# A change to a kernel

A Trainium2 kernel in raw Bass. Each change is traced through the code before it is run; then its result is given, and at the end why.

## The inputs

From the reference program:

~~~python
D_MODEL = 2048
BATCH = 1
SEQ = 256
DEPTH = 1
N_MEM = 256
MLA_HEADS = 16
QK_NOPE_DIM = 128
QK_ROPE_DIM = 64
V_HEAD_DIM = 128
KV_LORA_RANK = 512
QK_HEAD_DIM = QK_NOPE_DIM + QK_ROPE_DIM
SOFTMAX_SCALE = QK_HEAD_DIM ** -0.5
ROPE_THETA = 10000.0
Q_BLOCK = 128
LRU_WIDTH = D_MODEL
LRU_BLOCKS = 16
LRU_BLOCK_DIM = LRU_WIDTH // LRU_BLOCKS
LRU_CONV_WIDTH = 4
LRU_C = 8.0
X_HEADS = 4
X_HEAD_DIM = 128
D_FF = 5632
FFN_CONV_WIDTH = 3
EPS = 1e-6
Q_COLS = MLA_HEADS * QK_HEAD_DIM
IN_SIZES = (Q_COLS, KV_LORA_RANK, QK_ROPE_DIM, LRU_WIDTH, LRU_WIDTH, D_MODEL, D_MODEL)
IN_COLS = sum(IN_SIZES)
IN_SPLIT_IDX = tuple(int(v) for v in np.cumsum(IN_SIZES)[:-1])
kernel_name = "hybrid_mla_rglru_gated_merge_layer"
~~~

The reference program's inputs, by name, type and shape:

~~~text
x: float32 [1, 256, 2048]
mem: float32 [1, 256, 2048]
positions: int32 [1, 256]
g_pre_mix: float32 [1, 2048]
g_post_mix: float32 [1, 2048]
w_in: float32 [1, 2048, 11840]
g_ckv: float32 [1, 512]
w_ukv: float32 [1, 512, 4096]
w_o_mla: float32 [1, 2048, 2048]
w_conv_lru: float32 [1, 4, 2048]
b_conv_lru: float32 [1, 2048]
w_rg: float32 [1, 16, 128, 128]
b_rg: float32 [1, 16, 128]
w_ig: float32 [1, 16, 128, 128]
b_ig: float32 [1, 16, 128]
lru_lambda: float32 [1, 2048]
w_o_lru: float32 [1, 2048, 2048]
w_out: float32 [1, 2048, 2048]
g_pre_x: float32 [1, 2048]
g_post_x: float32 [1, 2048]
g_mem: float32 [1, 2048]
w_cq: float32 [1, 2048, 512]
w_ck: float32 [1, 2048, 512]
w_cv: float32 [1, 2048, 512]
w_co: float32 [1, 512, 2048]
g_pre_ffn: float32 [1, 2048]
g_post_ffn: float32 [1, 2048]
w_up: float32 [1, 2048, 11264]
w_fconv: float32 [1, 3, 11264]
b_fconv: float32 [1, 11264]
w_down: float32 [1, 5632, 2048]
~~~

## The kernel

This version passes the check below. Parts that the changes do not touch are left out, as marked.

~~~python
from contextlib import ExitStack
import concourse.bass as bass
from concourse import mybir
F32 = mybir.dt.float32
F32R = mybir.dt.float32r
I32 = mybir.dt.int32
ALU = mybir.AluOpType
ACT = mybir.ActivationFunctionType
AX = mybir.AxisListType.X
P = 128
D = 2048
T = 256
KT = D // P
HEADS, NOPE, ROPE = 16, 128, 64
# ... lines 15 to 22 left out
SLOTS = 4
LEAD = 2
OFF_CKV = HEADS * QH
OFF_LX = OFF_CKV + RANK + ROPE
OFF_LY = OFF_LX + D
OFF_GM = OFF_LY + D
OFF_GL = OFF_GM + D
# ... lines 30 to 38 left out
TERMS = [(0, 0), (1, 0), (0, 1)]
XSCALE = 128 ** -0.5
Q_ORDER = [1, 2, 0]
NEG = -1e30
G_PRE_MIX, G_POST_MIX, G_PRE_X, G_POST_X, G_MEM, G_PRE_FFN, G_POST_FFN, B_CONV = range(0, 128, 16)
W_CONV, B_RG, B_IG, LAM, G_CKV = 128, 192, 208, 224, 240
W_F, B_F = 256, 640
class Phase:
    def __init__(self, after, trips, ends):
        self.trips, self.ends, self.n = trips, ends, len(ends)
        self.p0 = after.p_end if after else 0
        self.t0 = after.t_end if after else 0
        self.g0 = after.g_end if after else 0
        self.used, self.done, g = [], [], 0
        for e in ends:
            self.done += [g + j + 1 for j in range(e)]
            g += max(e, 1)
            self.used.append(g)
        self.steps, self.tiles = g, sum(ends)
        self.p_end = self.p0 + self.n * trips
        self.t_end = self.t0 + self.tiles * trips
        self.g_end = self.g0 + self.steps * trips
        assert self.n % SLOTS == 0
    def p(self, i, c):
        return i * self.n + self.p0 + c
    def t(self, i, j):
        return i * self.tiles + self.t0 + j
    def g(self, i, off):
        return i * self.steps + self.g0 + off
    def landed(self, i, c):
        return i * (16 * self.n // SLOTS) + 16 * ((self.p0 + c) // SLOTS + 1)
class Tally:
    def __init__(self, eng, sem):
        self.eng, self.sem, self.n, self.off = eng, sem, 0, 0
    def mark(self, ins):
        ins.then_inc(self.sem, 1)
        self.n += 1
        return ins
    def now(self):
        return self.off + self.n
    def wait(self):
        self.eng.wait_ge(self.sem, self.now())
    def link(self, ins):
        self.mark(ins)
        self.wait()
PH_A = Phase(None, 1, [0] * 7 + [1])
# ... lines 85 to 94 stand in the diff
PH_CV = Phase(PH_CQ, 1, [0, 2, 0, 2])
PH_CO = Phase(PH_CV, 1, [0] * 4)
PH_UP, PH_DN, _last = [], [], PH_CO
for _first, _count in GROUPS:
    PH_UP.append(Phase(_last, _count // 2, [0, 2, 0, 2]))
# ... lines 100 to 102 left out
def build(nc, a, out):
    def w3(ap):
        return ap.rearrange("(k p) c -> p k c", p=P)
    w_in, w_ukv, w_om, w_ol, w_out = (w3(a[n][0]) for n in ("w_in", "w_ukv", "w_o_mla", "w_o_lru", "w_out"))
# ... lines 107 to 113 left out
    with ExitStack() as ctx:
        def sb(name, shape, dt=F32):
            return ctx.enter_context(nc.sbuf_tensor(name, shape, dt))
        def sem(name):
            return ctx.enter_context(nc.semaphore(name))
        raw = sb("raw", [P, SLOTS, 2048])
        wsp = sb("wsp", [P, SLOTS, 2, 2048], F32R)
        hsp = sb("hsp", [P, KT, 2 * T], F32R)
        asp = sb("asp", [P, KT, 2 * T], F32R)
        big_a = sb("big_a", [P, KT, T])
        big_b = sb("big_b", [P, KT, T])
        scr = sb("scr", [P, 4096])
        cr = sb("cr", [P, 4, T])
# ... lines 127 to 133 left out
        st = sb("st", [P, 96])
        nst = sb("nst", [P, 4, 20])
        ps = ctx.enter_context(nc.psum_tensor("ps", [P, 8, 512], F32))
        def s(c, n=1):
            return scr[:, c * T:(c + n) * T]
        a_tok = big_a[:, :, :].rearrange("p (m k) t -> p m (k t)", m=2)
        b_tok = big_b[:, :, :].rearrange("p (m k) t -> p m (k t)", m=2)
# ... lines 141 to 151 left out
        PT = [scr[:, 2048 + 384 * e:2048 + 384 * e + 384] for e in range(2)]
        QRAW, QROPE, ROTT = s(11), s(12), s(13)
        QN = [s(14), s(15)]
        VC = scr[:, 768:1280].rearrange("p (m e d) -> p m e d", m=2, e=2)
        KC = [cur[:, e * T:(e + 1) * T] for e in range(2)]
# ... lines 157 to 163 stand in the diff
        g_res = scr[:, 4 * T:12 * T]
        junk, junk3 = ([scr[:, n * T:(n + 2) * T] for n in at] for at in ((0, 2), (12, 14)))
# ... lines 166 to 168 left out
        UR, UC = [s(0), s(1), s(4), s(5)], [s(2), s(3), s(6), s(7)]
        HID = [s(12), s(13)]
        landed = [sem(f"landed{n}") for n in range(SLOTS)]
        hi_done, lo_done, gemm_step = sem("hi_done"), sem("lo_done"), sem("gemm_step")
        cross_done, tile_out = sem("cross_done"), sem("tile_out")
        dve_self, pool_self = sem("dve_self"), sem("pool_self")
        x_in = [sem(f"x_in{n}") for n in range(8)]
        par_in, pos_in, gate_w_in, mem_in, x2_in = (
# ... lines 177 to 181 left out
        par_turned, par_ready = sem("par_turned"), sem("par_ready")
        x_sq, x_scaled, x_turned, x_hi, x_lo = (sem(n) for n in ("x_sq", "x_scaled", "x_turned", "x_hi", "x_lo"))
        ckv_mm, ckv_sq, ckv_out, ckv_scaled, ckv_turned, ckv_hi, ckv_lo = (
            sem(n) for n in ("ckv_mm", "ckv_sq", "ckv_out", "ckv_scaled", "ckv_turned", "ckv_hi", "ckv_lo"))
        var_ready, root_ready = sem("var_ready"), sem("root_ready")
        angle_ready, table_ready = sem("angle_ready"), sem("table_ready")
        rot_done, roped = sem("rot_done"), sem("roped")
# ... lines 189 to 200 stand in the diff
        g_mix_in, wo_mm, wo_sq, wo_gain = (sem(n) for n in ("g_mix_in", "wo_mm", "wo_sq", "wo_gain"))
        x2_out, x2_sq, x2_scale, x2_turned, x2_hi, x2_lo = (
            sem(n) for n in ("x2_out", "x2_sq", "x2_scale", "x2_turned", "x2_hi", "x2_lo"))
        g_x_in, co_mm, co_sq, co_gain, diag_made = (sem(n) for n in ("g_x_in", "co_mm", "co_sq", "co_gain", "diag_made"))
        x3_turned, x3_hi, x3_lo, x3_out, x3_sq, rr_mm = (
            sem(n) for n in ("x3_turned", "x3_hi", "x3_lo", "x3_out", "x3_sq", "rr_mm"))
# ... lines 207 to 222 left out
        def quarter(b):
            return slice(b * 512, (b + 1) * 512)
# ... lines 225 to 227 left out
        def load_rows(eng, rows):
            eng.wait_ge(prow_zero, 1)
            for tile, at, name in rows:
                src = a[name]
# ... lines 232 to 235 left out
                if name == "w_conv_lru":
                    src = src[0].rearrange("k (r c) -> (k r) c", c=P)
                elif name in ("b_rg", "b_ig"):
                    src = src[0]
                else:
                    src = src[0].rearrange("(r c) -> r c", c=P)
                n = src.shape[0]
                eng.dma_start(PROW[at:at + n, tile, :], src).then_inc(par_in, 16)
        def xst(h, n):
            at = 64 + 8 * h + 2 * n
            return st[:, at:at + 2]
        def col(base, m):
# ... lines 248 to 255 left out
        def rounds(eng, ph, body, first_apart=False, last_apart=False):
            first, n = int(first_apart), ph.trips - last_apart
            if first_apart:
                body(0)
            if n - first == 1:
                body(first)
            else:
                with eng.Fori(first, n) as i:
                    body(i)
            if last_apart:
                body(ph.trips - 1)
        @block.sync
        def _(sp):
            def piece(ph, i, c, k, cols, src):
                if not isinstance(i, int) or ph.p(i, c) >= SLOTS:
                    sp.wait_ge(lo_done, ph.p(i, c) - SLOTS + 1)
                slot = (ph.p0 + c) % SLOTS
                dst = raw[:, slot, 0:k * cols].rearrange("p (k c) -> p k c", k=k)
                sp.dma_start(dst, src).then_inc(landed[slot], 16)
            def wide(ph, i, c, w, col):
                h = KT // 2
                piece(ph, i, c, h, T, w[:, (c % 2) * h:(c % 2) * h + h, bass.ds(col, T)])
            def plain(ph, w, base=0):
                def body(i):
                    for c in range(4):
                        wide(ph, i, c, w, i * 512 + base + (c // 2) * T)
                rounds(sp, ph, body)
            def q_cols(ph, unit0):
                def body(i):
                    for c in range(4):
                        piece(ph, i, c, 4, 2 * QH, w_in[:, 4 * c:4 * c + 4, bass.ds(i * (2 * QH) + unit0 * 2 * QH, 2 * QH)])
# ... lines 287 to 299 left out
            sp.dma_start(invf[:, :], a["inv_freq"]).then_inc(pos_in, 16)
# ... lines 301 to 303 left out
            def ukv(i):
                for c in range(4):
# ... lines 306 to 324 stand in the diff
            plain(PH_CK, w_ck)
            plain(PH_CQ, w_cq)
            plain(PH_CV, w_cv)
            for c in range(4):
                piece(PH_CO, 0, c, 1, D, w_co[:, c:c + 1, :])
# ... lines 330 to 340 left out
            for m in range(2):
                for b in range(4):
                    sp.wait_ge(fin_out, 4 * m + b + 1)
                    cols = slice(b * 512, (b + 1) * 512)
# ... lines 345 to 347 left out
        def _(pe):
            last_in = {}
            def enter(ph, banks):
                need = max([last_in[b] + 1 for n, b in enumerate(banks)
                            if b in last_in and last_in[b] > ph.t0 + n - len(banks)] or [0])
                if need:
                    pe.wait_ge(tile_out, need)
                for n, b in enumerate(banks):
                    last_in[b] = ph.t_end - len(banks) + n
            def claim(ph, i, j, back=4):
                if not isinstance(i, int) or ph.t(i, j) >= back:
                    pe.wait_ge(tile_out, ph.t(i, j) + 1 - back)
            def arrive(ph, i, c):
                pe.wait_ge(lo_done, ph.p(i, c) + 1)
# ... lines 362 to 387 left out
            def wide_piece(ph, i, c, src, ready=None, paced=False):
                u, h = c // 2, c % 2
                arrive(ph, i, c)
                order = [(j, k) for k in range(8) for j in range(2)] if paced else [(j, k) for j in range(2) for k in range(8)]
                for j, k in order:
                    if k == 0 and h == 0:
                        claim(ph, i, 2 * u + j)
                    if ready and j == 0:
                        ready(8 * h + k)
                    f, l = h == 0 and k == 0, h == 1 and k == 7
                    feature_tile(ph, i, c, 2 * u + j, 2 * u + j, c, lambda part, _, k=k, j=j: wtile(c, part, 8, k, j * P),
                                 8 * h + k, 1, src, f, l, l or (h == 0 and j == 1 and k == 7))
            def wide_unit(ph, i, u, src, between=None, ready=None):
                for c in (2 * u, 2 * u + 1):
# ... lines 402 to 413 stand in the diff
                    pe.matmul(ps[:, 7, 0:P], ident[:, :], ident[:, :], start=True, stop=True)
            warm(11)
            pe.wait_ge(g_in0, 16)
            pe.transpose(ps[:, 4, 0:P], GROW, ident[:, :]).then_inc(g_turned, 1)
            def turn(src_tok, k, bank, col, done):
                for m in range(2):
                    mm = pe.transpose(ps[:, bank, col + m * P:col + (m + 1) * P], src_tok[:, m, k * P:(k + 1) * P], ident[:, :])
                mm.then_inc(done, 1)
# ... lines 422 to 496 left out
            def attention(u, between):
# ... lines 498 to 531 left out
                mm.then_inc(pv_done, 1)
            pe.wait_ge(tile_out, PH_Q0.t_end)
# ... lines 534 to 550 stand in the diff
                    if c != 2:
                        return
                    pe.wait_ge(gate_w_in, i * 32 + 32)
                    for e in range(2):
                        pe.wait_ge(conv_done, i * 2 + e + 1)
                        if not isinstance(i, int) or i:
                            pe.wait_ge(gates_act, i * 4)
                        for g in range(2):
                            mm = pe.matmul(ps[:, 4 + e, g * T:(g + 1) * T], GW[:, g, e, :], XC[e], start=True, stop=True)
                        mm.then_inc(gates_mm, 1)
                wide_unit(PH_LRU, i, 0, hsp)
# ... lines 562 to 602 stand in the diff
                    if k % 4 == 0:
                        pe.wait_ge(x2_out, k // 2 + 2)
# ... lines 605 to 748 left out
        def _(act):
            load_x(act, 1)
            def root(n, out_, in_, scale=1.0):
                act.wait_ge(var_ready, n)
                act.activation(out_, in_, ACT.Sqrt, scale=scale).then_inc(root_ready, 1)
            def hi(ph, i, c):
                p0 = ph.p0 + c
                if isinstance(i, int) and ph.p(i, c) >= PIECES:
                    return
                if c >= SLOTS and c - SLOTS < ph.n:
                    act.wait_ge(gemm_step, ph.g(i, ph.used[c - SLOTS]))
                elif not isinstance(i, int) or ph.g(i, 0) > 0:
                    act.wait_ge(gemm_step, ph.g(i, 0))
                act.wait_ge(landed[p0 % SLOTS], ph.landed(i, c))
                n = piece_size(ph, c)
                act.activation(wsp[:, p0 % SLOTS, 0, 0:n], raw[:, p0 % SLOTS, 0:n], ACT.Copy).then_inc(hi_done, 1)
            def cross(ph, i, j, slot=None, bank=None, scaled=None):
                slot = j % 4 if slot is None else slot
                bank = j % 4 if bank is None else bank
                act.wait_ge(gemm_step, ph.g(i, ph.done[j]))
                if not isinstance(i, int) or ph.t(i, j) >= 3:
                    act.wait_ge(tile_out, ph.t(i, j) - 2)
# ... lines 771 to 784 stand in the diff
                for m in range(2):
                    act.wait_ge(x_in[4 * m + b], 16)
                    act.activation(b_tok[:, m, quarter(b)], a_tok[:, m, quarter(b)], ACT.Square,
                                   accum_out=nst[:, 3, 4 * m + b:4 * m + b + 1]).then_inc(x_sq, 1)
# ... lines 789 to 837 left out
            def attention(u, ph, i, between):
# ... lines 839 to 843 left out
                for e in range(2):
                    act.wait_ge(neg_max, u * 2 + e + 1)
                    for q in range(2):
                        n = 2 * e + q
                        blk = PR[e][:, P * q:P * q + P * (q + 1)]
                        act.activation(blk, blk, ACT.Exp, bias=st[:, 12 + n:13 + n],
                                       accum_out=st[:, 16 + n:17 + n]).then_inc(exps_done, 1)
# ... lines 851 to 858 left out
                act.activation(asp[:, bass.ds(u * 2, 2), 0:T], ps[:, 6, :].rearrange("p (e t) -> p e t", e=2),
                               ACT.Copy).then_inc(o_hi, 1)
            def q_tiles(i, part):
                if part:
# ... lines 863 to 891 stand in the diff
                    act.activation(YY[e], YY[e], ACT.Gelu_apprx_tanh).then_inc(y_act, 1)
            def y_hi(i):
                for e in range(2):
                    act.wait_ge(hrg, i * 2 + e + 1)
                    act.activation(asp[:, bass.ds(i * 2 + e, 1), 0:T].rearrange("p a t -> p (a t)"), YY[e],
                                   ACT.Copy).then_inc(hrg_hi, 1)
            def lru(i):
# ... lines 899 to 919 left out
                if not isinstance(i, int) or i < ph.trips - 1:
                    for g, w in enumerate((w_rg, w_ig)):
                        act.dma_start(GW[:, g, :, :], w[:, bass.ds(i * 2 + 2, 2), :]).then_inc(gate_w_in, 16)
                hi(ph, i, 5)
                for e in range(2):
# ... lines 925 to 953 stand in the diff
                    act.activation(asp[:, k, 0:T], ps[:, 4 + (k // 2) % 4, (k % 2) * T:(k % 2 + 1) * T], ACT.Copy,
                                   scale=par[:, G_MEM + k:G_MEM + k + 1]).then_inc(mem_hi, 1)
            def square(out_, in_, norm, m, b):
                return act.activation(out_, in_, ACT.Square, accum_out=nst[:, norm, 4 * m + b:4 * m + b + 1])
# ... lines 958 to 964 left out
            def root2(n, norm, ms):
                root(n, nst[:, norm, 10 + ms.start:10 + ms.stop], nst[:, norm, 8 + ms.start:8 + ms.stop])
# ... lines 967 to 977 stand in the diff
            def x2_high(ks):
                for k in ks:
                    act.wait_ge(x2_turned, k - k % 2 + 2)
                    act.activation(hsp[:, k, 0:T], ps[:, 4 + (k // 2) % 4, (k % 2) * T:(k % 2 + 1) * T], ACT.Copy,
# ... lines 982 to 1115 left out
            for m in range(2):
                for b in range(4):
                    act.wait_ge(y_out, 8 * (len(GROUPS) - 1) + 4 * m + b + 1)
                    act.activation(sq_junk[:, b * 512:(b + 1) * 512], y_tok[:, m, b * 512:(b + 1) * 512], ACT.Square,
                                   accum_out=st[:, 40 + 4 * m + b:41 + 4 * m + b]).then_inc(fin_sq, 1)
                root(9 + m, st[:, 4 + m:5 + m], st[:, 2 + m:3 + m])
        @block.vector
        def _(dve):
            own = Tally(dve, dve_self)
            def lo(ph, i, c):
                p0 = ph.p0 + c
                if isinstance(i, int) and ph.p(i, c) >= PIECES:
                    return
                dve.wait_ge(hi_done, ph.p(i, c) + 1)
                n, slot = piece_size(ph, c), p0 % SLOTS
                dve.tensor_tensor(wsp[:, slot, 1, 0:n], raw[:, slot, 0:n], wsp[:, slot, 0, 0:n].bitcast(F32),
                                  ALU.subtract).then_inc(lo_done, 1)
            def add(ph, i, j, dst, slot=None, bank=None):
                slot = j % 4 if slot is None else slot
                bank = j % 4 if bank is None else bank
                dve.wait_ge(cross_done, ph.t(i, j) + 1)
                return dve.tensor_tensor(dst, ps[:, bank, 0:T], cr[:, slot, :], ALU.add)
            def tile_at(buf, m):
                return buf[:, bass.ds(m, 1), :].rearrange("p a t -> p (a t)")
            def small_rms(n, src_sem, count):
                dve.wait_ge(src_sem, count)
                dve.tensor_scalar(st[:, 2:4], st[:, 0:2], 1.0 / D, EPS, ALU.mult, ALU.add).then_inc(var_ready, 1)
                dve.wait_ge(root_ready, n)
                newton(st[:, 2:4], st[:, 4:6], st[:, 6:8], st[:, 26:28])
            def newton(v, root_, r0, r):
# ... lines 1146 to 1149 left out
                ins = dve.tensor_tensor(r, r, r0, ALU.mult)
# ... lines 1151 to 1198 left out
            for to in (0, 64):
                ins = dve.tensor_tensor(KRAW[to:to + 64, :], ps[64:P, 4, 0:T], cr[64:P, 3, :], ALU.add)
# ... lines 1201 to 1224 left out
            def rotate(n, dst, src):
# ... lines 1226 to 1228 left out
                dve.tensor_tensor(dst, dst, ROTT, ALU.add).then_inc(roped, 1)
            lo(PH_Q0, 0, 4)
            lo(PH_Q0, 0, 5)
            def q_out(ph, i):
                low, high = slice(0, 64), slice(64, P)
                moves = {1: [(low, QRAW, low), (high, QN[1], low)],
                         2: [(low, QN[1], high), (high, QRAW, high)]}
                for n, b in enumerate(Q_ORDER):
                    dve.wait_ge(cross_done, ph.t(i, n) + 1)
                    if b == 0:
                        ins = dve.tensor_tensor(QN[0], ps[:, b, 0:T], cr[:, n, :], ALU.add)
                    else:
                        for src, dst, to in moves[b]:
                            ins = dve.tensor_tensor(dst[to, :], ps[src, b, 0:T], cr[src, n, :], ALU.add)
                    ins.then_inc(tile_out, 1)
# ... lines 1244 to 1265 left out
            def attention(u, ph, i, between, per=0):
# ... lines 1267 to 1286 left out
                dve.tensor_tensor(asp[:, bass.ds(u * 2, 2), T:2 * T], ps[:, 6, :].rearrange("p (e t) -> p e t", e=2),
                                  asp[:, bass.ds(u * 2, 2), 0:T].bitcast(F32), ALU.subtract).then_inc(o_lo, 1)
            n0 = own.n
            dve.wait_ge(mask_made, 2)
# ... lines 1291 to 1323 stand in the diff
                own.n, own.off = n0, i * 8
                lo(ph, i, 2)
                lo(ph, i, 3)
                for e in range(2):
                    add(ph, i, e, XR[e]).then_inc(tile_out, 1)
# ... lines 1329 to 1332 left out
                for d in (1, 2, 3):
                    for e in range(2):
                        dve.wait_ge(dve_self, own.now() - 1 + (e if d == 3 else 0))
                        ins = dve.scalar_tensor_tensor(out=XC[e][:, d:T], in0=XR[e][:, 0:T - d],
# ... lines 1337 to 1358 left out
            def y_lo(i):
                for e in range(2):
                    dve.wait_ge(hrg_hi, i * 2 + e + 1)
                    m = asp[:, bass.ds(i * 2 + e, 1), :].rearrange("p a t -> p (a t)")
# ... lines 1363 to 1388 stand in the diff
                    dve.scalar_tensor_tensor(out=asp[:, k, T:2 * T], in0=ps[:, 4 + (k // 2) % 4, (k % 2) * T:(k % 2 + 1) * T],
                                             scalar=par[:, G_MEM + k:G_MEM + k + 1], in1=asp[:, k, 0:T].bitcast(F32),
                                             op0=ALU.mult, op1=ALU.subtract).then_inc(mem_lo, 1)
            def wo_gains(ns):
                for n in ns:
                    dve.wait_ge(wo_sq, n + 1)
                    m, cols = wo_cols(n)
                    dve.tensor_tensor(b_tok[:, m, cols], ps[:, n, :], g_res[:, cols], ALU.mult).then_inc(wo_gain, 1)
            def make_diag(norm, m):
                dve.tensor_scalar(diag[m], ident[:, :], nst[:, norm, 14 + m:15 + m], None, ALU.mult).then_inc(diag_made, 1)
# ... lines 1399 to 1406 stand in the diff
                    dve.wait_ge(mem_turned, KT)
                    wo_gains(range(4))
# ... lines 1409 to 1626 left out
        def _(pool):
# ... lines 1628 to 1639 left out
            def attention(u):
                if not isinstance(u, int):
                    pool.wait_ge(pv_done, u)
                pool.tensor_copy(cur[:, :].rearrange("p (e t) -> p e t", e=2), big_a[:, bass.ds(u * 2, 2), :]).then_inc(kv_cur, 1)
                pool.tensor_copy(scr[:, 768:1280].rearrange("p (m d) -> p m d", m=2), b_tok[:, :, bass.ds(u * T, T)]).then_inc(kv_cur, 1)
                for e in range(2):
                    pool.wait_ge(sums_inv, u * 2 + e + 1)
                    for q in range(2):
                        n = 2 * e + q
                        blk = PR[e][:, P * q:P * q + P * (q + 1)]
                        inv = st[:, 20 + n:21 + n].to_broadcast([P, P * (q + 1)])
                        pool.tensor_tensor(blk, blk, inv, ALU.mult).then_inc(probs_ready, 1)
# ... lines 1652 to 1655 left out
            n0 = own.n
# ... lines 1657 to 1661 left out
            def lru(i):
# ... lines 1663 to 1665 left out
                for e in range(2):
# ... lines 1667 to 1670 left out
                    own.mark(pool.tensor_tensor(SQT[e], SQT[e], RC[e], ALU.mult))
                    own.link(pool.tensor_scalar(RC[e], RC[e], 2.0, -1.0, ALU.mult, ALU.add))
                    pool.tensor_tensor(SQT[e], SQT[e], IG[e], ALU.mult).then_inc(lru_a, 1)
                assert own.n == n0 + 6
# ... lines 1675 to 1691 stand in the diff
                        done = i * 2 + f0 + e
                        pool.wait_ge(gelu_done, done + 1)
                        pool.wait_ge(up_conv, i * 4 + 2 * f0 + 2 + e + 1)
                        if not isinstance(i, int) or f0:
# ... lines 1696 to 1716 left out
~~~

## The check

Each version is built for the chip and then run in the instruction-level simulator with its race detector on. The run must end, and the outputs must be finite and agree with the reference within bounds. A version can fail by a data race, a semaphore race, a deadlock, NaN or inf, wrong values, a read of memory that it has not written, or a refusal by the build. The simulator fills memory that was never written with NaN and refuses most reads of bytes that still belong to an earlier tile. The race detector takes semaphore waits and drains, with what follows from them, as order. Queue order serves between TensorE's matmuls and transposes, except in the row-tile case below; on another engine it does not order a compute instruction's write after an earlier compute instruction's read, whatever the distance. It also counts as data races, when nothing orders them, two engines on one PSUM bank and 32-partition quadrant, reads included; two matmuls from different row tiles of one tiling mode into one bank and quadrant; and two Pool instructions in which different Q7 cores both read or both write the same 16 partitions, the cores being counted from each operand's start partition. A wait on an engine's compute instruction covers its earlier compute instructions. Most reads of SBUF or PSUM bytes last written under another tensor's name are refused, padding included.

## Change 1, to the kernel above

~~~diff
--- before.py
+++ after.py
@@ -85,10 +85,10 @@
 PH_Q0 = Phase(PH_A, 1, [0, 0, 0, 3])
 PH_UKV = Phase(PH_Q0, 2, [4] * 4)
 PH_Q = Phase(PH_UKV, HEADS // 2 - 1, [0, 0, 0, 3])
-PH_GM = Phase(PH_Q, 4, [0, 2, 0, 2])
-PH_OM = Phase(PH_GM, 4, [0, 2, 0, 2])
+PH_GM = Phase(PH_Q, 2, [0, 0, 0, 2] * 2)
+PH_OM = Phase(PH_GM, 2, [0, 0, 0, 2] * 2)
 PH_LRU = Phase(PH_OM, 8, [0, 2, 0, 2])
-PH_OL = Phase(PH_LRU, 8, [0, 2, 0, 2])
+PH_OL = Phase(PH_LRU, 4, [0, 0, 0, 2] * 2)
 PH_WO = Phase(PH_OL, 4, [0] * 4)
 PH_CK = Phase(PH_WO, 1, [0, 2, 0, 2])
 PH_CQ = Phase(PH_CK, 1, [0, 2, 0, 2])
@@ -157,7 +157,7 @@
         GW = cur[:, :].rearrange("p (g e j) -> p g e j", g=2, e=2)
         XR, XC, RG, IG = ([s(n), s(n + 1)] for n in (0, 2, 4, 6))
         TH, SQT, RC, YY = ([s(n), s(n + 1)] for n in (8, 10, 12, 14))
-        OL_O, OL_G = [s(0), s(1)], [s(2), s(3)]
+        OLG = [s(0, 2), s(2, 2)]
         CVT = scr[:, 0:4 * T].rearrange("p (m d) -> p m d", m=2)
         CKT = [s(12 + j) for j in range(4)]
         RR = s(11)
@@ -189,12 +189,11 @@
         scores_done, neg_max, exps_done, sums_inv, probs_ready, probs_turned, probs_copied, pv_done, o_hi, o_lo = (
             sem(n) for n in ("scores_done", "neg_max", "exps_done", "sums_inv", "probs_ready", "probs_turned",
                              "probs_copied", "pv_done", "o_hi", "o_lo"))
-        gate_done = sem("gate_done")
         conv_done, gates_mm, gates_act, lru_t, lru_root, lru_a, lru_scan, y_act, hrg, hrg_hi, hrg_lo = (
             sem(n) for n in ("conv_done", "gates_mm", "gates_act", "lru_t", "lru_root", "lru_a", "lru_scan",
                              "y_act", "hrg", "hrg_hi", "hrg_lo"))
         lru_rc = sem("lru_rc")
-        olg_sig, merged_out, m_hi, m_lo = sem("olg_sig"), sem("merged_out"), sem("m_hi"), sem("m_lo")
+        merged_out, m_turned, m_hi, m_lo = sem("merged_out"), sem("m_turned"), sem("m_hi"), sem("m_lo")
         mem_sq, mem_scaled, mem_turned, mem_hi, mem_lo = (
             sem(n) for n in ("mem_sq", "mem_scaled", "mem_turned", "mem_hi", "mem_lo"))
         rms_ready = sem("rms_ready")
@@ -306,19 +305,26 @@
                     piece(PH_UKV, i, c, RT, 512, w_ukv[:, :, bass.ds(i * 2048 + c * 512, 512)])
             rounds(sp, PH_UKV, ukv)
             q_cols(PH_Q, 1)
-            plain(PH_GM, w_in, OFF_GM)
-            plain(PH_OM, w_om)
+            def quarter_rows(ph, i, c, w, col):
+                piece(ph, i, c, 4, 512, w[:, 4 * (c % 4):4 * (c % 4) + 4, bass.ds(col, 512)])
+            def tokens(ph, w, base=0):
+                for i in range(ph.trips):
+                    for c in range(8):
+                        quarter_rows(ph, i, c, w, i * 1024 + base + (c // 4) * 512)
+            tokens(PH_GM, w_in, OFF_GM)
+            tokens(PH_OM, w_om)
             def lru(i):
                 for c in range(4):
                     wide(PH_LRU, i, c, w_in, i * T + (OFF_LX if c < 2 else OFF_LY))
             rounds(sp, PH_LRU, lru)
             def o_lru(i):
-                for c in range(4):
-                    if c < 2:
-                        wide(PH_OL, i, c, w_in, i * T + OFF_GL)
+                for c in range(8):
+                    if c < 4:
+                        quarter_rows(PH_OL, i, c, w_in, i * 512 + OFF_GL)
                     else:
-                        wide(PH_OL, i, c, w_ol, i * 2 * P)
-            rounds(sp, PH_OL, o_lru)
+                        quarter_rows(PH_OL, i, c, w_ol, i * 512)
+            for i in range(PH_OL.trips):
+                o_lru(i)
             for p in range(16):
                 k, c0 = 2 * (p % 8), (p // 8) * 1024
                 piece(PH_WO, p // 4, p % 4, 2, 1024, w_out[:, k:k + 2, c0:c0 + 1024])
@@ -402,12 +408,22 @@
                     wide_piece(ph, i, c, src, ready, paced=ready is not None)
                     if between:
                         between(c)
-            def plain(ph, src):
-                enter(ph, [0, 1, 2, 3])
-                def body(i):
-                    for u in range(2):
-                        wide_unit(ph, i, u, src)
-                rounds(pe, ph, body)
+            def rows_mm(bank, src, k, m, c, cols, first, last):
+                for t, (part, low) in enumerate(TERMS):
+                    mm = pe.matmul(ps[:, bank, :], src[:, k, low * T + m * P:low * T + (m + 1) * P], wsp[:, c, part, cols],
+                                   start=(first and t == 0), stop=(last and t == 2))
+                return mm
+            def token_piece(ph, i, c, src, banks, back=4):
+                q, j0 = c % 4, 2 * (c // 4)
+                arrive(ph, i, c)
+                for m in range(2):
+                    if q == 0:
+                        claim(ph, i, j0 + m, back)
+                    for k in range(4):
+                        mm = rows_mm(banks[j0 % 4 + m], src, 4 * q + k, m, q, slice(k * 512, (k + 1) * 512),
+                                     q == 0 and k == 0, q == 3 and k == 3)
+                    if q == 3 or m == 1:
+                        mm.then_inc(gemm_step, 1)
             pe.wait_ge(consts_made, 2)
             def warm(count):
                 for _ in range(count):
@@ -534,17 +550,20 @@
             for n, b in enumerate(Q_ORDER):
                 last_in[b] = PH_Q.t_end - 3 + n
             rounds(pe, PH_Q, lambda i: attention(i, lambda c: q_piece(PH_Q, i, c)), first_apart=True)
-            enter(PH_GM, [0, 1, 2, 3])
-            def scores_read(k):
-                if k == 7:
-                    pe.wait_ge(neg_max, HEADS)
-            attention(HEADS // 2 - 1,
-                      lambda c: wide_piece(PH_GM, 0, c, hsp, ready=scores_read if c == 2 else None))
-            with pe.Fori(1, PH_GM.trips) as i:
-                for c in range(4):
-                    wide_piece(PH_GM, i, c, hsp)
+            gm_banks = [1, 2, 0, 3]
+            attention(HEADS // 2 - 1, lambda c: token_piece(PH_GM, 0, c, hsp, gm_banks, back=3))
+            pe.wait_ge(neg_max, HEADS)
+            for c in range(4, 8):
+                token_piece(PH_GM, 0, c, hsp, gm_banks, back=3)
+            for c in range(8):
+                token_piece(PH_GM, 1, c, hsp, gm_banks)
+            for n, b in enumerate(gm_banks):
+                last_in[b] = PH_GM.t_end - 4 + n
             pe.wait_ge(o_lo, HEADS // 2)
-            plain(PH_OM, asp)
+            enter(PH_OM, [0, 1, 2, 3])
+            for i in range(PH_OM.trips):
+                for c in range(8):
+                    token_piece(PH_OM, i, c, asp, [0, 1, 2, 3])
             enter(PH_LRU, [0, 1, 2, 3])
             def lru(i):
                 def gates(c):
@@ -562,41 +581,54 @@
                 wide_unit(PH_LRU, i, 1, hsp, between=gates)
             rounds(pe, PH_LRU, lru, first_apart=True)
             enter(PH_OL, [0, 1, 2, 3])
+            def turn_merged(ks):
+                for k in ks:
+                    if k % 4 == 0:
+                        pe.wait_ge(merged_out, 2 * (k // 4) + 2)
+                    if k >= 8 and k % 2 == 0:
+                        pe.wait_ge(m_lo, k - 6)
+                    turn(a_tok, k, 4 + k // 2 % 4, (k % 2) * T, m_turned)
             def o_lru(i):
-                wide_unit(PH_OL, i, 0, hsp)
-                pe.wait_ge(hrg_lo, KT)
-                wide_unit(PH_OL, i, 1, asp)
-            rounds(pe, PH_OL, o_lru)
-            def rows_mm(bank, src, k, m, c, cols, first, last):
-                for t, (part, low) in enumerate(TERMS):
-                    mm = pe.matmul(ps[:, bank, :], src[:, k, low * T + m * P:low * T + (m + 1) * P], wsp[:, c, part, cols],
-                                   start=(first and t == 0), stop=(last and t == 2))
-                return mm
+                last = isinstance(i, int) and i == PH_OL.trips - 1
+                for c in range(8):
+                    if c == 4:
+                        pe.wait_ge(hrg_lo, KT)
+                    token_piece(PH_OL, i, c, hsp if c < 4 else asp, [0, 1, 2, 3])
+                    if last and c == 3:
+                        pe.wait_ge(gates_act, 2 * KT)
+                        turn_merged(range(8))
+                    if last and c == 5:
+                        turn_merged(range(8, 12))
+            rounds(pe, PH_OL, o_lru, first_apart=True, last_apart=True)
             def turn_mem(ks):
                 for k in ks:
+                    if k == 0:
+                        pe.wait_ge(m_lo, KT)
                     if k >= 8 and k % 2 == 0:
                         pe.wait_ge(mem_lo, k - 6)
                     turn(b_tok, k, 4 + k // 2 % 4, (k % 2) * T, mem_turned)
             for p in range(16):
                 arrive(PH_WO, p // 4, p % 4)
                 if p < 8:
-                    pe.wait_ge(m_lo, p + 1)
+                    pe.wait_ge(m_lo, 2 * p + 2)
                 if p == 8:
                     pe.wait_ge(mem_lo, KT)
-                for k in (2 * (p % 8), 2 * (p % 8) + 1):
-                    for m in range(2):
-                        if p == 0 and k == 0:
-                            pe.wait_ge(tile_out, PH_OL.t_end - 2 + 2 * m)
-                        for b in range(2):
-                            at = (k % 2) * 1024 + b * 512
-                            mm = rows_mm(4 * (p // 8) + 2 * m + b, hsp, k, m, p % 4, slice(at, at + 512), k == 0, k == KT - 1)
-                            if k == KT - 1 and (m, b) != (1, 1):
-                                mm.then_inc(wo_mm, 1)
+                pair = (2 * (p % 8), 2 * (p % 8) + 1)
+                for m, k in [(m, k) for m in range(2) for k in pair] if p == 0 else [(m, k) for k in pair for m in range(2)]:
+                    if p == 0 and k == 0:
+                        pe.wait_ge(tile_out, PH_OL.t_end - 2 + 2 * m)
+                    for b in range(2):
+                        at = (k % 2) * 1024 + b * 512
+                        mm = rows_mm(4 * (p // 8) + 2 * m + b, hsp, k, m, p % 4, slice(at, at + 512), k == 0, k == KT - 1)
+                        if k == KT - 1 and (m, b) != (1, 1):
+                            mm.then_inc(wo_mm, 1)
                 mm.then_inc(gemm_step, 1)
                 if p == 0:
+                    turn_merged(range(12, KT))
+                if p == 2:
                     pe.wait_ge(mem_scaled, 2)
                     turn_mem(range(8))
-                if p == 3:
+                if p == 5:
                     turn_mem(range(8, KT))
             def turn_x2(c):
                 for k in X2_TURNS[c]:
@@ -771,14 +803,10 @@
                 if scaled is not None:
                     act.wait_ge(up_ready, scaled)
                 act.activation(cr[:, slot, :], ps[:, bank, T:2 * T], ACT.Copy).then_inc(cross_done, 1)
-            def plain(ph):
-                def body(i):
-                    for c in range(4):
-                        hi(ph, i, c + LEAD)
-                        if c % 2:
-                            for e in range(2):
-                                cross(ph, i, c - 1 + e)
-                rounds(act, ph, body)
+            def gate(ph, i, j, bank, dst):
+                act.wait_ge(gemm_step, ph.g(i, ph.done[j]))
+                act.wait_ge(tile_out, ph.t(i, j))
+                act.activation(dst, ps[:, bank, :], ACT.Sigmoid).then_inc(tile_out, 1)
             act.wait_ge(consts_made, 1)
             act.activation(st[:, 95:96], ones[:, 0:1], ACT.Sqrt)
             for b in range(4):
@@ -863,29 +891,30 @@
                     for n, b in enumerate(Q_ORDER):
                         cross(PH_Q, i, n, slot=n, bank=b)
             rounds(act, PH_Q, lambda i: attention(i, PH_Q, i, lambda part: q_tiles(i, part)))
-            def gm_tiles(i, part):
-                for e in range(2):
-                    cross(PH_GM, i, 2 * part + e)
-                for e in range(2):
-                    act.wait_ge(tile_out, PH_GM.t(i, 2 * part + e + 1))
-                    m = big_a[:, bass.ds(i * 4 + 2 * part + e, 1), :].rearrange("p a t -> p (a t)")
-                    act.activation(m, m, ACT.Sigmoid).then_inc(gate_done, 1)
-            attention(HEADS // 2 - 1, PH_GM, 0, lambda part: gm_tiles(0, part))
+            def gm_gates(i, half):
+                for m in range(2):
+                    gate(PH_GM, i, 2 * half + m, [1, 2, 0, 3][2 * half + m], a_tok[:, m, quarter(2 * i + half)])
+            attention(HEADS // 2 - 1, PH_GM, 0, lambda part: part and gm_gates(0, 0))
             for m in range(2):
                 act.dma_start(b_tok[:, m, :], mem_tok[:, m, :]).then_inc(mem_in, 16)
             for g, w in enumerate((w_rg, w_ig)):
                 act.dma_start(GW[:, g, :, :], w[:, 0:2, :]).then_inc(gate_w_in, 16)
-            with act.Fori(1, PH_GM.trips) as i:
-                for part in range(2):
-                    hi(PH_GM, i, 2 * part + 2)
-                    hi(PH_GM, i, 2 * part + 3)
-                    gm_tiles(i, part)
-            act.wait_ge(mem_in, 32)
-            for m in range(2):
-                act.activation(scr[:, 2048:4096], b_tok[:, m, :], ACT.Square, accum_out=st[:, m:m + 1]).then_inc(mem_sq, 1)
-                act.wait_ge(mem_sq, m + 1)
-            root(3, st[:, 4:6], st[:, 2:4])
-            plain(PH_OM)
+            for c in range(4, 8):
+                hi(PH_GM, 0, c + LEAD)
+            gm_gates(0, 1)
+            for c in range(8):
+                hi(PH_GM, 1, c + LEAD)
+                if c % 4 == 3:
+                    gm_gates(1, c // 4)
+            for i in range(PH_OM.trips):
+                for c in range(8):
+                    hi(PH_OM, i, c + LEAD)
+                    if i == 0 and c < 2:
+                        act.wait_ge(mem_in, 32)
+                        act.activation(scr[:, 2048:4096], b_tok[:, c, :], ACT.Square, accum_out=st[:, c:c + 1]).then_inc(mem_sq, 1)
+                        act.wait_ge(mem_sq, c + 1)
+                    if i == 0 and c == 2:
+                        root(3, st[:, 4:6], st[:, 2:4])
             def y_gelu(i):
                 for e in range(2):
                     act.wait_ge(tile_out, PH_LRU.t(i, 0) + 3 + e)
@@ -925,29 +954,27 @@
                     cross(ph, i, 2 + e)
             rounds(act, PH_LRU, lru, first_apart=True, last_apart=True)
             y_gelu(PH_LRU.trips - 1)
-            def merged_hi(pairs):
-                for k in pairs:
-                    act.wait_ge(gemm_step, PH_OL.g(PH_OL.trips - 1, PH_OL.used[1]))
-                    act.wait_ge(merged_out, 2 * k + 2)
-                    act.activation(hsp[:, 2 * k:2 * k + 2, 0:T], big_a[:, 2 * k:2 * k + 2, :], ACT.Copy).then_inc(m_hi, 1)
+            def merged_hi(ks):
+                for k in ks:
+                    act.wait_ge(m_turned, k - k % 2 + 2)
+                    act.activation(hsp[:, k, 0:T], ps[:, 4 + k // 2 % 4, (k % 2) * T:(k % 2 + 1) * T], ACT.Copy).then_inc(m_hi, 1)
             def o_lru(i):
                 first, last = (isinstance(i, int) and i == n for n in (0, PH_OL.trips - 1))
-                for c in range(4):
+                for c in range(8):
                     hi(PH_OL, i, c + LEAD)
                     if first and c == 0:
                         y_hi(PH_LRU.trips - 1)
                         act.dma_start(g_res, a["g_post_mix"].to_broadcast([P, D])).then_inc(g_mix_in, 16)
-                    if last and c >= 2:
-                        merged_hi(range(4) if c == 2 else range(4, 7))
-                    if c % 2:
-                        for e in range(2):
-                            cross(PH_OL, i, c - 1 + e)
-                    if c == 1:
-                        for e in range(2):
-                            act.wait_ge(tile_out, PH_OL.t(i, e) + 1)
-                            act.activation(OL_G[e], OL_G[e], ACT.Sigmoid).then_inc(olg_sig, 1)
+                    if c == 3:
+                        if not first:
+                            act.wait_ge(merged_out, i * 2)
+                        for m in range(2):
+                            gate(PH_OL, i, m, m, OLG[m])
+                    if last and c == 4:
+                        merged_hi(range(8))
+                    if last and c == 6:
+                        merged_hi(range(8, 12))
             rounds(act, PH_OL, o_lru, first_apart=True, last_apart=True)
-            merged_hi([7])
             def mem_high(ks):
                 for k in ks:
                     act.wait_ge(mem_turned, k - k % 2 + 2)
@@ -967,11 +994,13 @@
             for p in range(16):
                 hi(PH_WO, p // 4, p % 4 + LEAD)
                 if p == 1:
+                    merged_hi(range(12, KT))
+                if p == 3:
                     mem_high(range(8))
+                if p == 6:
+                    mem_high(range(8, KT))
                 if p == 4:
-                    mem_high(range(8, KT))
-                if p == 5:
-                    act.wait_ge(m_lo, KT // 2)
+                    act.wait_ge(m_lo, KT)
                     act.dma_start(a_tok, x_tok).then_inc(x2_in, 16)
                 if p == 8:
                     wo_square(range(4))
@@ -1291,33 +1320,28 @@
             rounds(dve, PH_Q, lambda i: attention(i, PH_Q, i, lambda part: part and q_out(PH_Q, i), 8))
             assert own.n == n0 + 8
             own.n, own.off = n0 + 8 * PH_Q.trips, 0
-            def gm_tiles(i, part):
-                for e in range(2):
-                    add(PH_GM, i, 2 * part + e, tile_at(big_a, i * 4 + 2 * part + e)).then_inc(tile_out, 1)
-            attention(HEADS // 2 - 1, PH_GM, 0, lambda part: gm_tiles(0, part))
-            with dve.Fori(1, PH_GM.trips) as i:
-                for part in range(2):
-                    lo(PH_GM, i, 2 * part + 2)
-                    lo(PH_GM, i, 2 * part + 3)
-                    gm_tiles(i, part)
-            small_rms(3, mem_sq, 2)
-            for m in range(2):
-                dve.tensor_scalar(b_tok[:, m, :], b_tok[:, m, :], st[:, 26 + m:27 + m], None, ALU.mult).then_inc(mem_scaled, 1)
-            dve.wait_ge(gate_done, KT)
-            n0 = own.n
-            def om(i):
-                own.n, own.off = n0, i * 4
-                for c in range(4):
+            attention(HEADS // 2 - 1, PH_GM, 0, lambda part: None)
+            for c in range(4, 8):
+                lo(PH_GM, 0, c + LEAD)
+            for c in range(8):
+                lo(PH_GM, 1, c + LEAD)
+            def gated(i, half):
+                for m in range(2):
+                    j = 2 * half + m
+                    dve.wait_ge(gemm_step, PH_OM.g(i, PH_OM.done[j]))
+                    dve.wait_ge(tile_out, PH_OM.t(i, j))
+                    g = a_tok[:, m, quarter(2 * i + half)]
+                    dve.tensor_tensor(g, g, ps[:, j, :], ALU.mult).then_inc(tile_out, 1)
+            for i in range(PH_OM.trips):
+                for c in range(8):
                     lo(PH_OM, i, c + LEAD)
-                    if c % 2:
-                        for e in range(2):
-                            own.mark(add(PH_OM, i, c - 1 + e, cr[:, c - 1 + e, :]))
-                        for e in range(2):
-                            dve.wait_ge(dve_self, own.now() - 1 + e)
-                            g = tile_at(big_a, i * 4 + c - 1 + e)
-                            dve.tensor_tensor(g, g, cr[:, c - 1 + e, :], ALU.mult).then_inc(tile_out, 1)
-            rounds(dve, PH_OM, om)
-            own.n, own.off = n0 + 4 * PH_OM.trips, 0
+                    if i == 0 and c == 2:
+                        small_rms(3, mem_sq, 2)
+                    if i == 0 and c in (4, 5):
+                        m = c - 4
+                        dve.tensor_scalar(b_tok[:, m, :], b_tok[:, m, :], st[:, 26 + m:27 + m], None, ALU.mult).then_inc(mem_scaled, 1)
+                    if c % 4 == 3:
+                        gated(i, c // 4)
             n0 = own.n
             def lru(i):
                 ph = PH_LRU
@@ -1363,26 +1387,30 @@
                     dve.tensor_tensor(m[:, T:2 * T], YY[e], m[:, 0:T].bitcast(F32), ALU.subtract).then_inc(hrg_lo, 1)
             rounds(dve, PH_LRU, lru, first_apart=True)
             own.n, own.off = n0 + 8 * PH_LRU.trips, 0
-            def merged_lo(pairs):
-                for k in pairs:
-                    dve.wait_ge(m_hi, k + 1)
-                    dve.tensor_tensor(hsp[:, 2 * k:2 * k + 2, T:2 * T], big_a[:, 2 * k:2 * k + 2, :],
-                                      hsp[:, 2 * k:2 * k + 2, 0:T].bitcast(F32), ALU.subtract).then_inc(m_lo, 1)
+            def merged_lo(ks):
+                for k in ks:
+                    dve.wait_ge(m_hi, k - k % 2 + 2)
+                    dve.tensor_tensor(hsp[:, k, T:2 * T], ps[:, 4 + k // 2 % 4, (k % 2) * T:(k % 2 + 1) * T],
+                                      hsp[:, k, 0:T].bitcast(F32), ALU.subtract).then_inc(m_lo, 1)
             def o_lru(i):
                 first, last = (isinstance(i, int) and i == n for n in (0, PH_OL.trips - 1))
-                for c in range(4):
+                for c in range(8):
                     lo(PH_OL, i, c + LEAD)
                     if first and c == 0:
                         y_lo(PH_LRU.trips - 1)
-                    if last and c >= 2:
-                        merged_lo(range(4) if c == 2 else range(4, 7))
-                    if c % 2:
-                        if not first:
-                            dve.wait_ge(merged_out, i * 2)
-                        for e in range(2):
-                            add(PH_OL, i, c - 1 + e, (OL_G if c == 1 else OL_O)[e]).then_inc(tile_out, 1)
+                    if last and c == 4:
+                        merged_lo(range(8))
+                    if last and c == 6:
+                        merged_lo(range(8, 12))
+                for m in range(2):
+                    dve.wait_ge(gemm_step, PH_OL.g(i, PH_OL.done[2 + m]))
+                    dve.wait_ge(tile_out, PH_OL.t(i, 2 + m))
+                    dve.tensor_tensor(OLG[m], OLG[m], ps[:, 2 + m, :], ALU.mult).then_inc(tile_out, 1)
+                for m in range(2):
+                    dve.wait_ge(tile_out, PH_OL.t(i, 2 + m) + 1)
+                    g = a_tok[:, m, bass.ds(i * 512, 512)]
+                    dve.tensor_tensor(g, g, OLG[m], ALU.add).then_inc(merged_out, 1)
             rounds(dve, PH_OL, o_lru, first_apart=True, last_apart=True)
-            merged_lo([7])
             def mem_low(ks):
                 for k in ks:
                     dve.wait_ge(mem_hi, k - k % 2 + 2)
@@ -1399,8 +1427,10 @@
             for p in range(16):
                 lo(PH_WO, p // 4, p % 4 + LEAD)
                 if p == 1:
+                    merged_lo(range(12, KT))
+                if p == 3:
                     mem_low(range(8))
-                if p == 4:
+                if p == 6:
                     mem_low(range(8, KT))
                 if p == 8:
                     dve.wait_ge(g_mix_in, 16)
@@ -1675,17 +1705,6 @@
             rounds(pool, PH_LRU, lru, first_apart=True)
             y_mult(PH_LRU.trips - 1)
             own.n, own.off = n0 + 6 * PH_LRU.trips, 0
-            n1 = own.n
-            def o_lru(i):
-                own.n, own.off = n1, i * 2
-                for e in range(2):
-                    pool.wait_ge(olg_sig, i * 2 + e + 1)
-                    pool.wait_ge(tile_out, PH_OL.t(i, 2 + e) + 1)
-                    own.link(pool.tensor_tensor(OL_O[e], OL_O[e], OL_G[e], ALU.mult))
-                    g = big_a[:, bass.ds(i * 2 + e, 1), :].rearrange("p a t -> p (a t)")
-                    pool.tensor_tensor(g, g, OL_O[e], ALU.add).then_inc(merged_out, 1)
-            rounds(pool, PH_OL, o_lru)
-            own.n, own.off = n1 + 2 * PH_OL.trips, 0
             for (f0, fn), up in zip(GROUPS, PH_UP):
                 def up_round(i):
                     for e in range(2):
~~~

### Trace

1. The hunks in order.
 - Phases: PH_GM and PH_OM become 2 trips of 8 pieces, PH_OL 4 trips of 8. Tiles become 512 wide, 4 per trip.
 - Buffers: OL_O/OL_G become OLG, s(0..3) in scr.
 - Semaphores: `gate_done` and `olg_sig` go, `m_turned` comes.
 - Sync: quarter pieces of 4 k-rows by 512 columns into `raw`.
 - TensorE: `plain` goes. `rows_mm` moves up and `token_piece` is new, with gm_banks [1,2,0,3] and banks 0..3 for OM and OL. `turn_merged` uses banks 4..7, and the WO order changes.
 - ScalarE: `plain` goes. `gate` writes a Sigmoid from PSUM and increments `tile_out`. The memory squares move into PH_OM, and `merged_hi` reads PSUM.
 - VectorE: `gm_tiles` and `om` go, and `gated` multiplies PSUM into a_tok. OL multiplies and adds itself, and `merged_lo` reads PSUM.
 - Pool: `o_lru` goes.

2. Step counts. For ends [0,0,0,2,0,0,0,2], `Phase` gives used = [1,2,3,5,6,7,8,10], done = [4,5,9,10] and steps 10. `token_piece` does `if q == 3 or m == 1: mm.then_inc(gemm_step, 1)`. Pieces 0,1,2 give one each and piece 3 gives two; 4,5,6 one each and piece 7 two. That is 10, so `gemm_step` agrees.

3. Pieces and slots. PH_GM was 4*4 = 16 pieces and is 2*8 = 16; PH_OL was 8*4 = 32 and is 4*8 = 32. A piece is 4*512 = 2048 elements, which fills a `raw` slot exactly. `landed` advances 16*8/4 = 32 per trip, two arrivals per slot. `hi` for c = 8, 9 waits used[4] = 6 and used[5] = 7, the users of slots 0 and 1 just before. `hi` for c = 2, 3 waits `g(i, 0)`, all of the previous trip. The slots are safe. `piece_size` is not printed.

4. Tile counts. PH_A has 1 tile, PH_Q0 3 (t0 = 1), PH_UKV 16*2 = 32 (t0 = 4) and PH_Q 3*7 = 21 (t0 = 36). PH_GM therefore has t0 = 57, PH_OM t0 = 65, PH_LRU t0 = 73 and PH_OL t0 = 105.

5. Are the PH_GM banks free when claimed? Tile 57 goes to bank 1 with back=3 and waits `tile_out` 55, the release of tile 54, which was bank 1 under Q_ORDER. Tile 58 waits 56 for bank 2. Tile 59 in bank 0 waits 57. Bank 3 is written only after `pe.wait_ge(neg_max, HEADS)`. The second trip's tile 61 in bank 1 waits 58. `enter(PH_OM, ...)` computes need 64 for bank 0, whose last tile is 63. The bank reuse closes on printed waits, though the attention body is partly left out.

6. Who produces `tile_out` in PH_GM? `gate` waits `tile_out >= t(i, j)` and then increments. For (0,0) it waits 57, reached after the last `q_out`; the four gates of a trip follow one by one. PH_GM ends at 65. PH_OM's `gated` does the same on VectorE: it waits 65, multiplies, and gives 66. It ends at 73. The a_tok gates are read only after `tile_out` has counted every PH_GM gate, so removing `gate_done` leaves that dependency ordered.

7. Does `gate` overwrite K data in big_a still needed? a_tok[:, m, 0:512] is k blocks 0,1 and 8,9; the second half takes 2,3 and 10,11. The last attention copies blocks 14,15, which are written only by gm_gates(1, 1), after the last attention. No overlap appears there.

8. The memory statistic in PH_OM. ScalarE squares at c = 0, 1 and takes `root(3, ...)` at c = 2. VectorE calls `small_rms(3, mem_sq, 2)` at its c = 2 after lo of piece 4. That lo needs hi of piece 4, which ScalarE issues before its root. The two engines meet without a circle.

9. What else did the removed blocks increment? The old PH_GM, PH_OM and PH_OL tiles all went through `cross`, which ends `act.activation(cr[:, slot, :], ps[:, bank, T:2 * T], ACT.Copy).then_inc(cross_done, 1)`. The new `gate` increments only `tile_out`; `gated` and the PH_OL multiply also increment only `tile_out`. Does a later wait still count `cross_done` over all tiles? `add` is unchanged: `dve.wait_ge(cross_done, ph.t(i, j) + 1)`, and `t` adds `t0`, which includes the 8 tiles of PH_GM and 8 of PH_OM.

10. Numbers. At the last PH_Q trip, `q_out` waits `cross_done` for t(6, 2) + 1 = 36 + 18 + 2 + 1 = 57, so one crossing per tile is the convention there. PH_GM and PH_OM add none in the new code, leaving 57. In PH_LRU trip 0, `add(ph, i, e, XR[e])` with e = 0 waits `cross_done >= 74`. Is the gap filled by PH_LRU's own crossings? `cross` for tiles 0, 1, 2 waits `tile_out` 71, 72, 73, all of which can pass, giving at most 60. Tile 3 waits `tile_out >= 76 - 2 = 74`, which only VectorE's first `add` produces, and that `add` is what is stuck. ScalarE may stop earlier still, on gates that need `conv_done`.

11. Could an unseen increment supply the missing 16? The left-out lines are unchanged from a version where PH_GM and PH_OM supplied 32 crossings themselves. A standing surplus of 14 or more would have let `add` and `q_out` read cr before its copy, which the passing version could not survive. Every hunk that replaces crossings is printed, and none touches `cross_done`. VectorE therefore halts in PH_LRU trip 0, `conv_done` never comes, TensorE stops at the gates matmul or at a claim, and Sync stops on `lo_done`.

12. The remaining places, briefly. In PH_OL, ScalarE's second write of OLG waits `merged_out, i * 2`, which covers VectorE's adds of the previous trip. `turn_merged` for k = 0..3 waits `merged_out` 2 and for k = 4 waits 4, matching two increments per 512 columns. Banks 4..7 are reused for k >= 8 after `m_lo` k - 6. WO's p waits `m_lo` 2p + 2, so p = 6 needs 14, supplied at p = 1 by merged_lo(range(12, KT)). A PSUM operand with one SBUF tensor is legal for VectorE. These parts look sound but are not reached.

13. Weighing. The phases before PH_LRU show no race or bad value in the printed lines. The missing `cross_done` increments hold on every schedule: 60 at most against 74 needed, with the next crossing behind the blocked engine. The forecast is a hang at VectorE's first `add` in PH_LRU.

Verdict before the run: it deadlocks (chance of passing: 4 in 100).

### Result

The version deadlocked.

~~~text
DeadlockException: Deadlock detected!
simulate(): machine quiescent with 62 timeline(s) still parked — deadlock:
  core 0 I-10701: parked on SemWait { wait: SyncWait { sync_type: semaphore, id: 165, ant_name: Some("gates_act"), wait_mode: sem_ge_imm, wait_value: Some(2), wait_reg: None }, receive_overhead_ns: 35 }
  core 0 I-10895: parked on SemWait { wait: SyncWait { sync_type: semaphore, id: 105, ant_name: Some("lo_done"), wait_mode: sem_ge_reg, wait_value: None, wait_reg: Some("SP_tmp_250") }, receive_overhead_ns: 0 }
  core 0 I-2472: parked on SemWait { wait: SyncWait { sync_type: semaphore, id: 163, ant_name: Some("conv_done"), wait_mode: sem_ge_imm, wait_value: Some(1), wait_reg: None }, receive_overhead_ns: 29 }
[cut]
~~~

## Trying a fix

Steps 9 to 11 found this: `cross_done` stops at 60 against 74, so `conv_done` 1 and `gates_act` 2 never come; `lo_done` follows, and the message is cut. PH_OL repeats the slip for 16 tiles. Two ScalarE increments per `gate` restore both totals, keeping every `ph.t` wait.

~~~diff
--- before.py
+++ after.py
@@ -807,5 +807,7 @@
                 act.wait_ge(gemm_step, ph.g(i, ph.done[j]))
                 act.wait_ge(tile_out, ph.t(i, j))
-                act.activation(dst, ps[:, bank, :], ACT.Sigmoid).then_inc(tile_out, 1)
+                for n in range(2):
+                    act.activation(dst[:, n * P:(n + 1) * P], ps[:, bank, n * P:(n + 1) * P], ACT.Sigmoid).then_inc(cross_done, 1)
+                act.activation(dst[:, T:2 * T], ps[:, bank, T:2 * T], ACT.Sigmoid).then_inc(tile_out, 1)
             act.wait_ge(consts_made, 1)
             act.activation(st[:, 95:96], ones[:, 0:1], ACT.Sqrt)
~~~

Eight PH_GM gates give 16 increments, so `cross_done` is 73 when PH_LRU starts and its first crossing makes 74. Eight PH_OL gates give 16 more, from 105 to 121. All come from ScalarE in its order, and `tile_out` still follows the whole gate. The three column ranges cover 512 columns once. The main risk is a fault in PH_OL or PH_WO that the deadlock hid, or a left-out line tied to the old merge. Chance of passing: 66 in 100.

The patched version passed the check.

The pass bears out that the 16 increments missing before PH_LRU caused this deadlock; the printed part of the message shows no wait on `cross_done`. The 16 missing in PH_OL follow from the count alone, since the failing version never got that far. It is not a run on a chip. The patch cures it: the totals match `ph.t` again and no wait is added. It turns one activation per gate into three, and in PH_GM and PH_OL `cross_done` now counts parts of gates instead of copies into `cr`. The PH_OM tiles and the multiplied PH_OL tiles still add nothing; the second increment of each gate makes up for them. "stops at 60" is false: TensorE parks in the gates before piece 3, so tiles 2 and 3 never finish and the bound is 59.

## Why change 1 failed

The deciding rule comes from the code: a wait whose threshold is a running tile count is met only if the increments that can come before it add up to that threshold, whichever instructions bring them. In the printed lines of the failing version `cross_done` rises only in ScalarE's `cross`, while `add` waits `ph.t(i, j) + 1`, which counts every tile. Before the change every PH_GM, PH_OM and PH_OL tile passed through `cross`, which kept the two equal. On a chip the wait would never be met either, so the kernel would hang (not run there); the Trainium skill's "Debugging Trainium Hangs" lists unsatisfiable semaphore waits as a cause.

The trace in hindsight. The forecast was right, and by the real cause. Steps 9 and 10 decided it: 57 crossings against 74 needed, which recounts correctly. Step 10's "at most 60" is a loose bound, since tile 2 also needs piece 3, which TensorE never reaches; 59 is the bound. Step 11 left "the gates matmul or at a claim" open; the `conv_done` park settles it for the gates. Its inference that no unseen increment fills the gap fits the patched version, which passes with exactly the missing count supplied. Step 3 rested on the unprinted `piece_size`, and step 5 partly on a left-out attention body; the patched version keeps both and passes.

To carry over. When a change takes some tiles off a path that increments a semaphore, recompute every later wait on that semaphore whose threshold comes from a shared running tile count, starting with the first phase that still uses the path.
